# A change to a kernel

A Trainium2 kernel in Tile. Each change is traced through the code before it is run; then its result is given, and at the end why.

## The inputs

From the reference program:

~~~python
D_MODEL = 1024
BATCH = 1
SEQ = 2048
DEPTH = 1
D_MIX = D_MODEL
DN_WIDTH = D_MIX // 2
DN_HEADS = 4
DN_HEAD_DIM = DN_WIDTH // DN_HEADS
CONV_K = 4
DN_CHUNK = 64
SGU_WIDTH = D_MIX - DN_WIDTH
SGU_GROUPS = 4
SGU_GROUP_DIM = SGU_WIDTH // SGU_GROUPS
SGU_CHUNK = 128
IN_COLS = 4 * DN_WIDTH + 2 * DN_HEADS + 2 * SGU_WIDTH
MOE_GROUPS = 8
EXPERTS_PER_GROUP = 8
N_EXPERTS = MOE_GROUPS * EXPERTS_PER_GROUP
TOP_K = 2
D_EXPERT = D_MODEL // 2
MOE_BLOCK = 128
DEEPNORM_ALPHA = (2.0 * DEPTH) ** 0.25
DEEPNORM_BETA = (8.0 * DEPTH) ** -0.25
LN_EPS = 1e-5
RMS_EPS = 1e-6
kernel_name = "hybrid_deltanet_sgu_hmoe_deepnorm"
_first_inputs = setup_inputs
_narrow_inputs = setup_inputs
~~~

The reference program's inputs, by name, type and shape:

~~~text
x: float32 [1, 2048, 1024]
w_in: float32 [1, 1024, 3080]
conv_w: float32 [1, 4, 1536]
a_log: float32 [1, 4]
dt_bias: float32 [1, 4]
dn_norm_w: float32 [1, 128]
sgu_ln_g: float32 [1, 512]
sgu_ln_b: float32 [1, 512]
w_spatial: float32 [1, 4, 128, 128]
b_spatial: float32 [1, 4, 128]
w_out: float32 [1, 1024, 1024]
ln1_g: float32 [1, 1024]
ln1_b: float32 [1, 1024]
w_router_group: float32 [1, 1024, 8]
b_router_group: float32 [1, 8]
w_router_expert: float32 [1, 1024, 64]
b_router_expert: float32 [1, 64]
w_gate: float32 [1, 64, 1024, 512]
w_up: float32 [1, 64, 1024, 512]
w_down: float32 [1, 64, 512, 1024]
ln2_g: float32 [1, 1024]
ln2_b: float32 [1, 1024]
~~~

## The kernel

This version passes the check below. Parts that the changes do not touch are left out, as marked.

~~~python
import math
from contextlib import ExitStack
import numpy as np
import concourse.bass as bass
import concourse.tile as tile
from concourse import mybir
from concourse.masks import make_identity
F32 = mybir.dt.float32
FR = mybir.dt.float32r
BF = mybir.dt.bfloat16
I32 = mybir.dt.int32
U32 = mybir.dt.uint32
AF = mybir.ActivationFunctionType
OP = mybir.AluOpType
AX = mybir.AxisListType
PSUM = bass.MemoryType.PSUM
P = 128
D = 1024
S = 2048
NT = S // P
CH = 512
NCH = S // CH
TPC = CH // P
H = 4
KD = D // P
NE = 64
DE = 512
# ... lines 28 to 34 stand in the diff
    return ap.to_broadcast(shape)
def chain(*gens):
    for g in gens:
        yield from g
class Threads:
    def __init__(self):
        self.t = 0.0
        self.side = []
    def add(self, gen, prio, delay=0):
        s = [prio, self.t + delay, gen, True]
        self.side.append(s)
        self.side.sort(key=lambda x: x[0])
# ... lines 47 to 78 left out
class K:
    def __init__(self, tc, ins, out, scr):
        self.tc, self.nc, self.i, self.out, self.scr = tc, tc.nc, ins, out, scr
    def split(self, hi, lo, src):
        nc = self.nc
        nc.scalar.activation(hi, src, AF.Copy)
        nc.vector.tensor_tensor(lo, src, hi.bitcast(F32), OP.subtract)
    def mm3(self, out, xh, xl, wh, wl, start, stop):
        nc = self.nc
        nc.tensor.matmul(out, xh, wh, start=start, stop=False)
        nc.tensor.matmul(out, xh, wl, start=False, stop=False)
        nc.tensor.matmul(out, xl, wh, start=False, stop=stop)
    def consts(self, pool):
        nc = self.nc
        self.ident = pool.tile([P, P], F32, name="ident")
# ... lines 94 to 96 left out
    def rpow(self, out, in_, w):
        self.nc.gpsimd.tensor_tensor(out, in_, self.half[:, :w], OP.pow)
    def mixer(self, base, keep, moe_load):
        tc, nc, I = self.tc, self.nc, self.i
        ident = self.ident
        hb = [P, H, P]
        CB = 16
# ... lines 104 to 109 left out
        def pool(ctx, name, bufs, side, space=None):
            kw = {"space": space} if space is not None else {}
            return ctx.enter_context(tc.tile_pool(name=name, bufs=bufs, side=side, reuse_waits="tile", **kw))
        fp = pool(right, "m_f", 4, "right")
        tp = pool(right, "m_t", 2, "right")
        sp = pool(right, "m_s", 2, "right")
        psall = ExitStack()
        psb = pool(psall, "m_pb", 4, "left", PSUM)
        psd = pool(psall, "m_pd", 4, "left", PSUM)
        cp = pool(left, "m_c", 1, "left")
# ... lines 120 to 128 left out
        def rows(v):
            return bc(v.unsqueeze(2), hb)
# ... lines 131 to 136 left out
            def load(f):
                while f.next_load < len(f.src) and f.next_load < f.next_split + f.depth:
                    ap, n, width, dst = f.src[f.next_load]
                    r = f.wp.tile([P, f.width], F32, tag="raw", bufs=f.depth, name="wr")
                    rv = r[:, :n * width].rearrange("p (k n) -> p k n", k=n)
                    nc.sync.dma_start(rv, ap)
                    f.raw.append(rv)
                    f.next_load += 1
            def split(f):
                ap, n, width, dst = f.src[f.next_split]
                if dst is None:
                    hi = f.wp.tile([P, f.width], FR, tag="hi", bufs=f.parts, name="whi")[:, :n * width].rearrange("p (k n) -> p k n", k=n)
                    lo = f.wp.tile([P, f.width], FR, tag="lo", bufs=f.parts, name="wlo")[:, :n * width].rearrange("p (k n) -> p k n", k=n)
                else:
                    hi, lo = dst()
                f.load()
                self.split(hi, lo, f.raw.pop(0))
                f.out.append((hi, lo))
                f.next_split += 1
                f.load()
            def get(f):
                f.next_get += 1
                while f.next_split < min(f.limit, f.next_get + f.ahead):
                    f.split()
                return f.out.pop(0)
        GV = [(0, 4), (4, 4)]
        def xtile():
            return (xp.tile([P, 2, CH], FR, tag="xh", name="xh"), xp.tile([P, 2, CH], FR, tag="xl", name="xl"))
# ... lines 165 to 179 left out
        nc.gpsimd.affine_select(tri, ones, pattern=[[1, P]], compare_op=OP.is_ge, fill=0.0,
                                base=0, channel_multiplier=-1)
        gts = cp.tile([P, P], F32, name="gts")
        nc.gpsimd.affine_select(gts, ones, pattern=[[-1, P]], compare_op=OP.is_gt, fill=0.0,
                                base=0, channel_multiplier=1)
# ... lines 185 to 191 left out
        nc.sync.dma_start(sgg, I["sgu_g"])
        sgb = cp.tile([P, H], F32, name="sgb")
        nc.sync.dma_start(sgb, I["sgu_b"])
        dnw = cp.tile([P, 1], F32, name="dnw")
        nc.sync.dma_start(dnw, I["dn_w"])
        wsT = cp.tile(hb, F32, name="wsT")
# ... lines 198 to 204 stand in the diff
        id16 = cp.tile([P, CB, CB], F32, name="id16")
        hpos = cp.tile([P, 16], F32, name="hpos")
        carry = cp.tile([P, 12, 3], F32, name="carry")
        St = [sp.tile(hb, F32, name=f"S{z}", bufs=1) for z in range(2)]
# ... lines 209 to 215 stand in the diff
            nc.vector.memset(hpos, 0.5)
            for b in (16, 32, 64):
                t = cp.tile([P, P], F32, name=f"blk{b}")
                tv = t.rearrange("p (a c) -> p a c", c=b)
                nc.gpsimd.affine_select(tv, ones.rearrange("p (a c) -> p a c", c=b),
                                        pattern=[[-b, P // b], [0, b]], compare_op=OP.is_ge,
# ... lines 222 to 230 left out
            nc.gpsimd.affine_select(id16, bc(ones[:, 0:1].unsqueeze(2), [P, CB, CB]), pattern=[[1, CB], [-1, CB]],
                                    compare_op=OP.is_equal, fill=0.0, base=0, channel_multiplier=0)
            nc.scalar.activation(alog, alog, AF.Exp)
        def setup_cst():
            pr = psd.tile([P, 512], F32, tag="dn", name="prs")
            nc.tensor.matmul(pr, ones, wsT.rearrange("p g t -> p (g t)"), start=True, stop=True)
            for g in range(H):
# ... lines 238 to 247 stand in the diff
        def four(lhsT, rhs, name):
            p = psd.tile(hb, F32, tag="dn", name=name)
            for h in range(H):
                nc.tensor.matmul(p[:, h, :], lhsT(h), rhs(h), start=True, stop=True)
            return p
        def tfour(src, name):
            p = psd.tile(hb, F32, tag="dn", name=name)
# ... lines 255 to 269 left out
        def tokmajor(o, width, fin):
            ps = [psb.tile([P, 512], F32, tag="big", name="pz") for _ in range(TPC)]
            for k in range(KD):
                xpiece(o, k // 2)
                if k % 4 == 0:
                    hi, lo = o.feed.get()
# ... lines 276 to 282 left out
        def chmajor(o, fin, last=False):
# ... lines 284 to 287 left out
            ps = psb.tile([P, 512], F32, tag="big", name="pm")
# ... lines 289 to 379 left out
                mv = sp.tile([P, H, 2], F32, tag="mv", bufs=4, name="mv")
                for g in range(H):
                    st = sp.tile([P, 6], F32, tag="st", name="st")
                    nc.vector.bn_stats(st, o.vg[t][:, g * P:(g + 1) * P])
                    nc.vector.bn_aggr(mv[:, g, :], st)
                rs = sp.tile([P, H], F32, tag="rs", bufs=4, name="rs")
# ... lines 386 to 424 left out
            pg = psd.tile([P, 512], F32, tag="dn", name="pg")
# ... lines 426 to 438 left out
                pd = psd.tile([P, 512], F32, tag="dn", name="pd")
# ... lines 440 to 453 left out
            rk = o.rk = sp.tile(sh, F32, tag="rk", name="rk", bufs=1)
# ... lines 455 to 496 left out
            pr = sp.tile([P, CB, CB], F32, tag="pr", name="pr", bufs=1)
# ... lines 498 to 559 left out
                    T = fp.tile(hb, F32, tag="T", name="T")
# ... lines 561 to 589 left out
        def scan(o):
# ... lines 591 to 601 left out
            for t in range(TPC):
# ... lines 603 to 605 left out
                R = tp.tile(hb, F32, tag="R", bufs=1, name="R")
# ... lines 607 to 630 left out
        run = Threads()
# ... lines 632 to 645 left out
        cp2 = pool(base, "o_c", 1, "left")
        yp = pool(base, "o_y", 4, "left")
        wp2 = pool(base, "o_w", 2, "left")
        bp2 = pool(base, "o_b", 2, "left")
        sp2 = pool(base, "o_s", 1, "left")
        g1 = cp2.tile([P, D], F32, name="g1")
        nc.sync.dma_start(g1, I["ln1_g"].partition_broadcast(P))
        b1 = cp2.tile([P, D], F32, name="b1")
        nc.sync.dma_start(b1, I["ln1_b"].partition_broadcast(P))
        wr = cp2.tile([P, KD, 72], F32, name="wr")
        nc.sync.dma_start(wr, I["w_r"])
        br = cp2.tile([P, 72], F32, name="br")
# ... lines 658 to 667 stand in the diff
        nc.gpsimd.affine_select(lts, onesb, pattern=[[1, P]], compare_op=OP.is_gt, fill=0.0,
                                base=0, channel_multiplier=-1)
        eacc = cp2.tile([P, NE], BF, name="eacc")
        nc.vector.memset(eacc, 0.0)
        scat = []
        def ytile(kp, n):
            return lambda: (yp.tile([P, 2, CH], FR, tag="yh", name="yh").rearrange("p a (b n) -> p (a b) n", n=n),
                            yp.tile([P, 2, CH], FR, tag="yl", name="yl").rearrange("p a (b n) -> p (a b) n", n=n))
        units = [(c, 0, TPC) for c in range(NCH - 1)] + [(NCH - 1, t, 2) for t in range(0, TPC, 2)]
        pcs = []
        for c, t0, nt in units:
# ... lines 679 to 690 left out
        def main_c(o, side):
            c, t0, nt = o.unit
            kp, halves = 1024 // (nt * P), 1 if nt == TPC else 2
            o.xr, o.ln, o.done, yy = [], 0, 0, []
            o.st = sp2.tile([P, TPC, 2, 6], F32, tag="st", name="st2")
            def residual(t):
                rows_of.append((o, t))
                if len(rows_of) > NXR:
                    v, z = rows_of[-1 - NXR]
                    run.until(lambda: v.done > z)
                tt = c * TPC + t0 + t
                o.xr.append(bp2.tile([P, D], F32, tag="xr", bufs=NXR, name="xr"))
                nc.sync.dma_start(o.xr[t], I["x"][tt * P:(tt + 1) * P, :])
            for z in range(0, 2, halves):
                ps = [[psb.tile([P, 512], F32, tag="big", name="po2") for _ in range(halves)] for _ in range(nt)]
# ... lines 706 to 734 left out
        def norm(o):
            c, t0, nt = o.unit
            mv = sp2.tile([P, TPC, 2], F32, tag="mv", name="mv2")
            rs = sp2.tile([P, 2, TPC], F32, tag="rs", name="rs2")
            for t in range(nt):
                for z in range(2):
                    if z == 1 or nt < TPC:
                        nc.vector.bn_stats(o.st[:, t, z, :], o.xr[t][:, z * 512:(z + 1) * 512])
                nc.vector.bn_aggr(mv[:, t, :], o.st[:, t])
            nc.vector.tensor_scalar(rs[:, 0, :nt], mv[:, :nt, 1], LN_EPS, None, op0=OP.add)
            self.rpow(rs[:, 0, :nt], rs[:, 0, :nt], nt)
            yield 0, 1000
            nc.vector.scalar_tensor_tensor(rs[:, 1, :nt], mv[:, :nt, 0], -1.0, rs[:, 0, :nt], OP.mult, OP.mult)
            for t in range(nt + 1):
                if t < nt:
                    nc.scalar.activation(o.xr[t], o.xr[t], AF.Identity, bias=rs[:, 1, t:t + 1], scale=rs[:, 0, t:t + 1])
                if t > 0:
                    xr = o.xr[t - 1]
                    nc.vector.tensor_tensor(xr, xr, g1, OP.mult)
                    (nc.gpsimd if t % 2 else nc.vector).tensor_tensor(xr, xr, b1, OP.add)
                    o.ln = t
                yield 0, 700
        def logits(o):
            c, t0, nt = o.unit
            t0 += c * TPC
            o.pl = psd.tile([P, TPC, 72], F32, tag="dn", name="pl")
            for t, xr in enumerate(o.xr):
# ... lines 762 to 764 left out
                for z in range(2):
                    pt = tfour(lambda k: xr[:, (4 * z + k) * P:(4 * z + k + 1) * P], "pt")
                    nc.scalar.activation(hT[:, 4 * z:4 * z + 4, :], pt, AF.Copy)
                yield 880, 2500
                nc.sync.dma_start(self.scr["h"][(t0 + t) * P:(t0 + t + 1) * P, :], xr)
                o.done = t + 1
                for k in range(KD):
                    nc.tensor.matmul(o.pl[:, t, :], hT[:, k, :], wr[:, k, :], start=k == 0, stop=k == KD - 1)
                yield 1000, 0
        def route(o):
# ... lines 775 to 781 stand in the diff
            o = O()
            o.unit, o.before = unit, before
            if u == 2:
                run.finish(prev.sc)
                run.finish(*prev.outs)
                right.close()
                moe_load()
                keep["ring"] = {i: [] for i in range(2)}
                loads = [lambda i=i, k=k: keep["ring"][i].append(self.load1(i, k)) for i in range(2) for k in range(12)]
            run.main(main_c(o, run.add))
            before = o
# ... lines 793 to 804 stand in the diff
            return sp.tile([P, TPC, n], dt, tag=tag, name=tag)[:, :T]
        gm, gi = s3(8, "gm"), s3(8, "gi", U32)
        for t in range(T):
            nc.vector.max(gm[:, t, :], lg[:, t, 0:8])
            nc.vector.max_index(gi[:, t, :], gm[:, t, :], lg[:, t, 0:8])
        yield 0, 500
# ... lines 811 to 831 left out
        ee = s3(2, "ee")
# ... lines 833 to 844 left out
        pp = psd.tile([P, T, NE], F32, tag="dn", name="pp2")
        for t in range(T):
            nc.tensor.matmul(pp[:, t, :], lts, EB[:, t, :], start=True, stop=False)
            for v in range(t):
                nc.tensor.matmul(pp[:, t, :], onesb, EB[:, v, :], start=False, stop=False)
            nc.tensor.matmul(pp[:, t, :], onesb, eacc, start=False, stop=True)
        for t in range(T):
            nc.vector.tensor_tensor(eacc, eacc, EB[:, t, :], OP.add)
        pg = s3(1, "pg")
# ... lines 854 to 868 stand in the diff
        nc.vector.tensor_reduce(po[:, :, 0:1], E1, AX.X, OP.add)
        nc.vector.tensor_tensor(E2, E2, pp, OP.mult)
        nc.vector.tensor_reduce(po[:, :, 1:2], E2, AX.X, OP.add)
        yield 0, 500
# ... lines 873 to 895 stand in the diff
                scat.append(ins)
# ... lines 897 to 991 stand in the diff
            wrow = cp.tile([P, 12], F32, name="wrow")
            nc.gpsimd.iota(wrow, pattern=[[1, 12]], base=0, channel_multiplier=12, allow_small_or_imprecise_dtypes=True)
            nc.vector.tensor_tensor(bl, bl, el, OP.add)
            nc.vector.tensor_scalar(li, el, float(NE), float(S * NE), op0=OP.is_ge, op1=OP.mult)
# ... lines 996 to 1024 stand in the diff
                    i, k = todo.pop(0)
                    seg[i].ws.append(load1(i, k))
                    held[0] += 1
            def split():
                if queue:
                    i, k = queue.pop(0)
# ... lines 1031 to 1041 stand in the diff
                g.xh = tp.tile([P, KD, P], FR, tag="xh", name="exh")
                g.xl = tp.tile([P, KD, P], FR, tag="xl", name="exl")
                for z in range(2):
                    pt = ps_t.tile([P, 4, P], F32, tag="tr", name="ept")
                    for k in range(4):
# ... lines 1047 to 1055 stand in the diff
                    g.pu = ps_g.tile([P, DE], F32, tag="gu", name="pu3")
                hi_, lo_ = g.parts[k]
                self.mm3(g.pg, g.xh[:, k, :], g.xl[:, k, :], hi_[:, :DE], lo_[:, :DE], k == 0, k == KD - 1)
                self.mm3(g.pu, g.xh[:, k, :], g.xl[:, k, :], hi_[:, DE:], lo_[:, DE:], k == 0, k == KD - 1)
            def hidden(g):
                g.sg = tp.tile([P, DE], F32, tag="sg", name="sg")
                nc.scalar.activation(g.sg, g.pg, AF.Silu)
                nc.vector.tensor_tensor(g.sg, g.sg, g.pu, OP.mult)
            def hidden_t(g):
                if g is None:
                    return
                pt = ps_t.tile([P, 4, P], F32, tag="tr", name="hpt")
                for k in range(4):
# ... lines 1069 to 1082 stand in the diff
                if g is None:
# ... lines 1084 to 1182 stand in the diff
                    self.mixer(base, keep, lambda: self.ring(ring))
# ... lines 1184 to 1197 stand in the diff
    x = a["x"][0]
    o["x"] = x
    o["xT"] = x.T.reshape(KD, P, NCH, CH).transpose(2, 1, 0, 3)
    w = a["w_in"][0]
    order = np.r_[512:1024, 1024:1536, 0:512, 1536:2048, 2056:2568]
    o["w_q"] = w[:, order].reshape(KD, P, 20, P).transpose(2, 1, 0, 3)
    order = np.r_[2048:2056, 2568:3080]
    o["w_v"] = w[:, order].reshape(KD, P, 2, 260).transpose(2, 1, 0, 3)
    order = np.r_[512:1024, 1024:1536, 0:512]
# ... lines 1207 to 1217 left out
    dn = a["w_down"][0].reshape(NE, DE // P, P, D)
    o["w_e"] = np.concatenate([gu, dn], 1).transpose(0, 2, 1, 3)
    return {k: np.ascontiguousarray(v) for k, v in o.items()}
_IN_ORDER = ["x", "xT", "w_q", "w_v", "conv_w", "w_sp", "b_sp", "sgu_g", "sgu_b", "dn_w", "a_log", "dt_b", "w_out",
             "ln1_g", "ln1_b", "ln2_g", "ln2_b", "w_r", "b_r", "w_e"]
def kernel(**inputs):
    import concourse.bacc as _bacc
    from concourse.bass_utils import run_bass_kernel_spmd as _run
# ... lines 1226 to 1237 stand in the diff
~~~

## The check

Each version is built for the chip and then run in the instruction-level simulator with its race detector on. The run must end, and the outputs must be finite and agree with the reference within bounds. A version can fail by a data race, a semaphore race, a deadlock, NaN or inf, wrong values, a read of memory that it has not written, or a refusal by the build. The simulator fills memory that was never written with NaN and refuses most reads of bytes that still belong to an earlier tile. Tile gives a tile its slot at its first write; tiles of one tag take their slots in the order in which the code first writes them, while other ready work may be reordered; a deadlock over slots is found when the kernel is built.

## Change 1, to the kernel above

~~~diff
--- before.py
+++ after.py
@@ -28,7 +28,10 @@
 ALPHA = 2.0 ** 0.25
 LN_EPS = 1e-5
 RMS_EPS = 1e-6
-ORDER = [g * 8 + j for j in range(8) for g in range(8)]
+NF = 4
+NBIG = 5
+RUN = (NE - NF - NBIG) // NBIG
+BLOCKS = NF + NBIG * (RUN + 2)
 NR = 24
 SENT = 4096
 def bc(ap, shape):
@@ -198,7 +201,6 @@
         nc.sync.dma_start(wsT, I["w_sp"])
         cst = cp.tile(hb, F32, name="cst")
         nc.sync.dma_start(cst.rearrange("p g t -> p (g t)"), I["b_sp"].partition_broadcast(P))
-        zero = cp.tile([P, 512], F32, name="zero")
         fill = cp.tile([P, 512], I32, name="fill")
         blk = {P: ones}
         bm = {}
@@ -209,7 +211,6 @@
         def setup():
             nc.gpsimd.affine_select(wsT, wsT, pattern=[[0, H], [1, P]], compare_op=OP.is_ge, fill=0.0,
                                     base=0, channel_multiplier=-1)
-            nc.gpsimd.memset(zero, 0.0)
             nc.gpsimd.memset(fill, SENT)
             nc.vector.memset(carry, 0.0)
             nc.vector.memset(St[0], 0.0)
@@ -238,10 +239,6 @@
                 nc.vector.scalar_tensor_tensor(cst[:, g, :], pr[:, g * P:(g + 1) * P], sgb[:, g:g + 1], cst[:, g, :],
                                                OP.mult, OP.add)
         prefills = []
-        zb = bc(zero.unsqueeze(1), [P, 4, 512])
-        pv = self.out[:S, :].rearrange("(p r) c -> p (r c)", p=P)
-        for z in range(8):
-            prefills.append((pv[:, z * 2048:(z + 1) * 2048], zb))
         tv = self.scr["tab"].rearrange("(p r) c -> p (r c)", p=P)
         for z in range(2):
             prefills.append((tv[:, z * 2048:(z + 1) * 2048], bc(fill.unsqueeze(1), [P, 4, 512])))
@@ -658,10 +655,11 @@
         nc.sync.dma_start(br, I["b_r"].partition_broadcast(P))
         io64 = cp2.tile([P, NE], F32, name="io64")
         nc.gpsimd.iota(io64, pattern=[[1, NE]], base=0, channel_multiplier=0, allow_small_or_imprecise_dtypes=True)
-        tok = cp2.tile([P, NT], I32, name="tok")
-        nc.gpsimd.iota(tok, pattern=[[P, NT]], base=0, channel_multiplier=1)
-        tokm = cp2.tile([P, NT], F32, name="tokm")
-        nc.gpsimd.iota(tokm, pattern=[[P, NT]], base=-SENT, channel_multiplier=1, allow_small_or_imprecise_dtypes=True)
+        rec = cp2.tile([P, NT, 2, 4], I32, name="rec")
+        nc.gpsimd.iota(rec[:, :, :, 0], pattern=[[P, NT], [0, 2]], base=0, channel_multiplier=1)
+        nc.gpsimd.iota(rec[:, :, :, 2], pattern=[[2 * P, NT], [1, 2]], base=0, channel_multiplier=2)
+        for j in range(2):
+            nc.vector.memset(rec[:, :, j, 3].bitcast(F32), ALPHA if j == 0 else 0.0)
         onesb = cp2.tile([P, P], BF, name="onesb")
         nc.vector.memset(onesb, 1.0)
         lts = cp2.tile([P, P], BF, name="lts")
@@ -775,7 +773,7 @@
             c, t0, nt = o.unit
             lg = sp2.tile([P, TPC, 72], F32, tag="lg", name="lg")[:, :nt]
             nc.vector.tensor_tensor(lg, o.pl[:, :nt], bc(br.unsqueeze(1), [P, nt, 72]), OP.add)
-            yield from self.route(c * TPC + t0, lg, sp2, psd, io64, tok, tokm, onesb, lts, eacc, scat)
+            yield from self.route(c * TPC + t0, lg, sp2, psd, io64, rec, onesb, lts, eacc, scat)
         prev.sc = run.add(chain(attn(prev), scan(prev)), 0)
         before = None
         for u, unit in enumerate(units):
@@ -793,12 +791,71 @@
         while loads:
             loads.pop(0)()
         run.finish()
+        self.plan(keep, sp2, cp2, psd, io64, onesb, lts, eacc)
+        psall.close()
+    def plan(self, keep, sp, cp, psd, io64, onesb, lts, eacc):
+        nc = self.nc
+        LB = BLOCKS - NF
+        per = [P, NBIG, RUN + 2]
+        code = cp.tile(per, F32, name="pcode")
+        nc.gpsimd.iota(code[:, :, :RUN], pattern=[[RUN, NBIG], [1, RUN]], base=0, channel_multiplier=0,
+                       allow_small_or_imprecise_dtypes=True)
+        nc.gpsimd.iota(code[:, :, RUN:], pattern=[[1, NBIG], [0, 2]], base=1000, channel_multiplier=0,
+                       allow_small_or_imprecise_dtypes=True)
+        base = cp.tile(per, F32, name="pbase")
+        nc.gpsimd.iota(base[:, :, :RUN + 1], pattern=[[0, NBIG], [0, RUN + 1]], base=0, channel_multiplier=NE,
+                       allow_small_or_imprecise_dtypes=True)
+        nc.gpsimd.iota(base[:, :, RUN + 1:], pattern=[[0, NBIG], [0, 1]], base=P * NE, channel_multiplier=NE,
+                       allow_small_or_imprecise_dtypes=True)
+        ecol = cp.tile([NE, P], BF, name="ecol")
+        nc.gpsimd.iota(ecol, pattern=[[0, P]], base=0, channel_multiplier=1, allow_small_or_imprecise_dtypes=True)
+        ep = cp.tile([NE, 1], F32, name="ep")
+        nc.gpsimd.iota(ep, pattern=[[0, 1]], base=0, channel_multiplier=1, allow_small_or_imprecise_dtypes=True)
+        other = cp.tile([NE, 1], F32, name="other")
+        nc.vector.tensor_scalar(other, ep, float(NF), None, op0=OP.is_ge)
         pc = psd.tile([P, NE], F32, tag="dn", name="pc")
         nc.tensor.matmul(pc, onesb, eacc, start=True, stop=True)
-        nc.vector.tensor_scalar(keep["nb"], pc, 127.0, None, op0=OP.add)
-        nc.sync.dma_start(keep["slots"], self.scr["tab"][0:P * NE, :].rearrange("(p e) c -> p e c", e=NE))
-        psall.close()
-    def route(self, t0, lg, sp, psd, io64, tok, tokm, onesb, lts, eacc, scat):
+        pcc = psd.tile([NE, 1], F32, tag="dn", name="pcc")
+        nc.tensor.matmul(pcc, eacc, onesb[:, 0:1], start=True, stop=True)
+        key = cp.tile([P, NE], F32, name="pkey")
+        nc.vector.scalar_tensor_tensor(key, pc, float(NE), io64, OP.mult, OP.subtract)
+        top = cp.tile([P, 8], F32, name="ptop")
+        nc.vector.max(top, key[:, NF:])
+        kc = cp.tile([NE, 1], F32, name="kc")
+        nc.vector.scalar_tensor_tensor(kc, pcc, float(NE), ep, OP.mult, OP.subtract)
+        fl = cp.tile([NE, 2], F32, name="fl")
+        nc.vector.tensor_scalar(fl[:, 1:2], kc, top[:NE, NBIG - 1:NBIG], None, op0=OP.is_ge)
+        nc.vector.tensor_tensor(fl[:, 1:2], fl[:, 1:2], other, OP.mult)
+        nc.vector.tensor_tensor(fl[:, 0:1], other, fl[:, 1:2], OP.subtract)
+        flb = cp.tile([NE, 2], BF, name="flb")
+        nc.vector.tensor_copy(flb, fl)
+        pr = psd.tile([NE, 2], F32, tag="dn", name="prk")
+        nc.tensor.matmul(pr, lts[:NE, :NE], flb, start=True, stop=True)
+        rk = cp.tile([NE, 2], F32, name="rk")
+        nc.vector.scalar_tensor_tensor(rk[:, 0:1], pr[:, 0:1], 1.0, fl[:, 0:1], OP.add, OP.mult)
+        nc.vector.scalar_tensor_tensor(rk[:, 1:2], pr[:, 1:2], 1001.0, fl[:, 1:2], OP.add, OP.mult)
+        cc = cp.tile([NE, 1], F32, name="cc")
+        nc.vector.scalar_tensor_tensor(cc, rk[:, 0:1], -1.0, rk[:, 1:2], OP.add, OP.add)
+        hit = cp.tile([NE, LB], BF, name="phit")
+        flat = "p a b -> p (a b)"
+        nc.vector.tensor_scalar(hit, code[:NE].rearrange(flat), cc, None, op0=OP.is_equal)
+        pp = psd.tile([P, LB], F32, tag="dn", name="pperm")
+        nc.tensor.matmul(pp, ecol, hit, start=True, stop=True)
+        nc.vector.tensor_copy(keep["perm"], pp[0:1, :])
+        nc.vector.tensor_tensor(keep["rows"][:, NF:], pp, base.rearrange(flat), OP.add)
+        nb, ov = cp.tile([P, NE], I32, name="nb"), keep["ov"]
+        nc.vector.tensor_scalar(nb, pc, 127.0, None, op0=OP.add)
+        nc.vector.tensor_scalar(nb, nb, 7, None, op0=OP.arith_shift_right)
+        nc.vector.tensor_copy(ov, nb)
+        nc.vector.tensor_scalar(keep["big"], key, top[:, NBIG - 1:NBIG], None, op0=OP.is_ge)
+        nc.vector.memset(keep["big"][:, :NF], 0.0)
+        nc.vector.tensor_scalar(ov, ov, -1.0, None, op0=OP.add)
+        nc.vector.tensor_tensor(ov, ov, keep["big"], OP.subtract)
+        nc.vector.tensor_scalar(ov, ov, 0.0, None, op0=OP.max)
+        t = cp.tile([P, 1], F32, name="nov")
+        nc.vector.tensor_reduce(t, ov, AX.X, OP.add)
+        nc.vector.tensor_copy(keep["n"], t)
+    def route(self, t0, lg, sp, psd, io64, rec, onesb, lts, eacc, scat):
         tc, nc = self.tc, self.nc
         T = lg.shape[1]
         def s3(n, tag, dt=F32):
@@ -854,15 +911,13 @@
         nc.vector.tensor_reduce(pg, ex, AX.X, OP.add)
         nc.vector.reciprocal(pg, pg)
         yield 500, 500
-        w2 = s3(2, "w2")
         r = s3(1, "r")
+        w2 = rec[:, t0:t0 + T, :, 1].bitcast(F32)
         nc.vector.tensor_scalar(r, d, 1.0, None, op0=OP.add)
         nc.vector.reciprocal(r, r)
-        nc.vector.tensor_tensor(w2[:, :, 0:1], r, pg, OP.mult)
-        nc.vector.tensor_tensor(w2[:, :, 1:2], d, w2[:, :, 0:1], OP.mult)
-        rec = sp.tile([P, TPC, 2, 4], I32, tag="rec", bufs=2, name="rec")[:, :T]
-        nc.vector.tensor_copy(rec[:, :, :, 0], bc(tok[:, t0:t0 + T].unsqueeze(2), [P, T, 2]))
-        nc.vector.tensor_copy(rec[:, :, :, 1].bitcast(F32), w2)
+        nc.vector.tensor_tensor(r, r, pg, OP.mult)
+        nc.vector.tensor_copy(w2[:, :, 0:1], r)
+        nc.vector.tensor_tensor(w2[:, :, 1:2], d, r, OP.mult)
         yield 0, 500
         po = s3(2, "po")
         nc.vector.tensor_tensor(E1, E1, pp, OP.mult)
@@ -873,23 +928,13 @@
         row = sp.tile([P, TPC, 2], I32, tag="row", bufs=2, name="row")[:, :T]
         rowv = s3(2, "rowv", I32)
         nc.vector.scalar_tensor_tensor(rowv, po, float(NE), ee, OP.mult, OP.add)
-        key, cf = s3(2, "key"), s3(2, "cf")
-        nc.vector.tensor_scalar(key, po, float(P), float(NE), op0=OP.is_ge, op1=OP.mult)
-        nc.vector.tensor_tensor(key, key, ee, OP.add)
-        nc.vector.tensor_tensor(cf[:, :, 0:1], key[:, :, 0:1], key[:, :, 1:2], OP.is_lt)
-        nc.vector.tensor_scalar(cf[:, :, 1:2], cf[:, :, 0:1], -1.0, 1.0, op0=OP.mult, op1=OP.add)
         yield 0, 500
-        tt = slice(t0, t0 + T)
-        nc.vector.scalar_tensor_tensor(rec[:, :, :, 2], cf[:, :, ::-1], float(S), bc(tokm[:, tt].unsqueeze(2), [P, T, 2]), OP.mult, OP.add)
-        nc.vector.tensor_scalar(rec[:, :, :, 2], rec[:, :, :, 2], SENT, None, op0=OP.add)
-        nc.vector.tensor_tensor(key, cf[:, :, ::-1], bc(tokm[:, tt].unsqueeze(2), [P, T, 2]), OP.mult)
-        nc.vector.tensor_scalar(rec[:, :, :, 3], key, float(SENT), None, op0=OP.add)
         for t in range(T):
             for j in range(2):
                 nc.gpsimd.tensor_copy(row[:, t, j:j + 1], rowv[:, t, j:j + 1])
                 ins = nc.gpsimd.indirect_dma_start(
                     out=self.scr["tab"], out_offset=bass.IndirectOffsetOnAxis(ap=row[:, t, j:j + 1].bitcast(U32), axis=0),
-                    in_=rec[:, t, j, :], in_offset=None)
+                    in_=rec[:, t0 + t, j, :], in_offset=None)
                 ins = getattr(ins, "ins", ins)
                 for other in scat:
                     tc.declare_no_dep(ins, other, reason="a row of the table belongs to one expert and one position")
@@ -897,95 +942,57 @@
     def phase3(self, ctx, keep):
         tc, nc, I = self.tc, self.nc, self.i
         LEAD = 3
+        NX = 3
+        NL = 33
+        NU = 6
         cp = ctx.enter_context(tc.tile_pool(name="p3c", bufs=1))
         wp = ctx.enter_context(tc.tile_pool(name="p3w", bufs=LEAD + 1))
         tp = ctx.enter_context(tc.tile_pool(name="p3t", bufs=2))
-        sp = ctx.enter_context(tc.tile_pool(name="p3s", bufs=4))
         ps_g = ctx.enter_context(tc.tile_pool(name="p3pg", bufs=4, space=PSUM))
         ps_d = ctx.enter_context(tc.tile_pool(name="p3pd", bufs=2, space=PSUM))
         ps_t = ctx.enter_context(tc.tile_pool(name="p3pt", bufs=2, space=PSUM))
         ident = self.ident
-        slots, nb = keep["slots"], keep["nb"]
-        NX = 3
-        NL = 33
-        NU = 6
-        g2 = cp.tile([P, D], F32, name="g2")
-        nc.sync.dma_start(g2, I["ln2_g"].partition_broadcast(P))
-        b2 = cp.tile([P, D], F32, name="b2")
-        nc.sync.dma_start(b2, I["ln2_b"].partition_broadcast(P))
         XG = [cp.tile([P, D], F32, name=f"XG{z}") for z in range(NX)]
         for z in range(NX):
             nc.vector.memset(XG[z], 0.0)
-        order = ORDER
-        sums = self.out[:S, :]
+        tix = cp.tile([P, BLOCKS + NU, 4], I32, name="tix")
+        lists = [cp.tile([P, NL + 1, 13], I32, name=f"lists{z}") for z in range(2)]
+        scatters = []
         def ioff(ap):
             return bass.IndirectOffsetOnAxis(ap=ap.bitcast(U32), axis=0)
-        def gather(xg, idx):
-            nc.gpsimd.indirect_dma_start(out=xg, out_offset=None, in_=self.scr["h"], in_offset=ioff(idx[:, 0:1]),
-                                         bounds_check=S - 1, oob_is_err=False)
-        scatters, gathers = [], []
-        def order_free(ins, i, others, every):
-            for j, other in others:
-                if every or (i - j) % 8:
-                    tc.declare_no_dep(ins, other, reason="other rows")
-        def start_f(i, xg, idx):
-            f = tp.tile([P, D], F32, tag="f", name="f", bufs=3)
-            nc.scalar.activation(f, xg, AF.Copy, scale=ALPHA)
-            if i is None or i >= 8:
-                ins = nc.gpsimd.indirect_dma_start(out=f, out_offset=None, in_=sums, in_offset=ioff(idx[:, 3:4]),
-                                                   bounds_check=S - 1, oob_is_err=False)
-                if i is not None:
-                    ins = getattr(ins, "ins", ins)
-                    order_free(ins, i, scatters, False)
-                    gathers.append((i, ins))
-            return f
-        def transp(xg):
-            a = tp.tile([P, KD, P], FR, tag="xh", name="exh")
-            b = tp.tile([P, KD, P], FR, tag="xl", name="exl")
-            for z in range(2):
-                pt = ps_t.tile([P, 4, P], F32, tag="tr", name="ept")
-                for k in range(4):
-                    nc.tensor.transpose(pt[:, k, :], xg[:, (4 * z + k) * P:(4 * z + k + 1) * P], ident)
-                zs = slice(4 * z, 4 * z + 4)
-                self.split(a[:, zs, :], b[:, zs, :], pt)
-            return a, b
-        lists = [cp.tile([P, NL + 1, 13], I32, name=f"lists{z}") for z in range(2)]
-        tix = cp.tile([P, 2 * NU + 1, 4], I32, name="tix")
-        nov = cp.tile([P, 1], I32, name="nov")
-        def table(ix, ls):
-            nc.gpsimd.indirect_dma_start(out=ix, out_offset=None, in_=self.scr["tab"], in_offset=ioff(ls[:, 12:13]),
+        def table(i, rows):
+            nc.gpsimd.indirect_dma_start(out=tix[:, i, :], out_offset=None, in_=self.scr["tab"], in_offset=ioff(rows),
                                          bounds_check=S * NE - 1, oob_is_err=False)
         def further():
-            ov = cp.tile([P, NE], F32, name="ov")
+            ov = keep["ov"]
             cum = [cp.tile([P, NE], F32, name=f"cum{z}") for z in range(2)]
-            nc.vector.tensor_scalar(nb, nb, 7, None, op0=OP.arith_shift_right)
-            nc.vector.tensor_copy(ov, nb)
-            nc.vector.tensor_scalar(ov, ov, -1.0, 0.0, op0=OP.add, op1=OP.max)
             src = ov
             for z in range(6):
                 d, n = cum[z % 2], 1 << z
                 nc.vector.tensor_copy(d[:, :n], src[:, :n])
                 nc.vector.tensor_tensor(d[:, n:], src[:, n:], src[:, :NE - n], OP.add)
                 src = d
-                yield
-            nc.vector.tensor_copy(nov, src[:, NE - 1:NE])
             el = cp.tile([P, NL + 1], F32, name="el")
             bl = cp.tile([P, NL + 1], F32, name="bl")
+            bb = cp.tile([P, NL + 1], F32, name="bb")
             li = cp.tile([P, NL + 1], F32, name="li")
             nc.gpsimd.iota(li, pattern=[[1, NL + 1]], base=0, channel_multiplier=0, allow_small_or_imprecise_dtypes=True)
+            io = cp.tile([P, NE], F32, name="io")
+            nc.gpsimd.iota(io, pattern=[[1, NE]], base=0, channel_multiplier=0, allow_small_or_imprecise_dtypes=True)
             for z in range(0, NL + 1, 8):
                 n = min(8, NL + 1 - z)
+                zz = slice(z, z + n)
                 t = tp.tile([P, 512], F32, tag="lt", name="lt", bufs=1).rearrange("p (l e) -> p l e", e=NE)[:, :n]
                 full = [P, n, NE]
-                nc.vector.tensor_tensor(t, bc(src.unsqueeze(1), full), bc(li[:, z:z + n].unsqueeze(2), full), OP.is_le)
-                yield
-                nc.vector.tensor_reduce(el[:, z:z + n], t, AX.X, OP.add)
-                yield
+                nc.vector.tensor_tensor(t, bc(src.unsqueeze(1), full), bc(li[:, zz].unsqueeze(2), full), OP.is_le)
+                nc.vector.tensor_reduce(el[:, zz], t, AX.X, OP.add)
                 nc.vector.tensor_tensor(t, t, bc(ov.unsqueeze(1), full), OP.mult)
-                yield
-                nc.vector.tensor_reduce(bl[:, z:z + n], t, AX.X, OP.add)
-                yield
+                nc.vector.tensor_reduce(bl[:, zz], t, AX.X, OP.add)
+                nc.vector.tensor_tensor(t, bc(io.unsqueeze(1), full), bc(el[:, zz].unsqueeze(2), full), OP.is_equal)
+                nc.vector.tensor_tensor(t, t, bc(keep["big"].unsqueeze(1), full), OP.mult)
+                nc.vector.tensor_reduce(bb[:, zz], t, AX.X, OP.add)
             nc.vector.scalar_tensor_tensor(bl, bl, -1.0, li, OP.mult, OP.add)
+            nc.vector.tensor_tensor(bl, bl, bb, OP.add)
             pt64 = cp.tile([P, 1], F32, name="pt64")
             nc.gpsimd.iota(pt64, pattern=[[0, 1]], base=P * NE, channel_multiplier=NE, allow_small_or_imprecise_dtypes=True)
             nc.vector.scalar_tensor_tensor(bl, bl, float(P * NE), bc(pt64, [P, NL + 1]), OP.mult, OP.add)
@@ -996,29 +1003,35 @@
             nc.vector.tensor_tensor(lists[0][:, :, 12], bl, li, OP.add)
             nc.vector.scalar_tensor_tensor(lists[0][:, :, :12], bc(el.unsqueeze(2), [P, NL + 1, 12]), float(P * 12),
                                            bc(wrow.unsqueeze(1), [P, NL + 1, 12]), OP.mult, OP.add)
-            nc.vector.memset(tix, SENT)
-            for l in range(2 * NU):
-                table(tix[:, l, :], lists[0][:, l, :])
-                yield
+            nc.vector.memset(tix[:, BLOCKS:, :], SENT)
         we = I["w_e"].rearrange("e p k n -> (e p k) n")
         def load1(i, k):
-            if i < NE:
+            if i < NF:
                 return self.load1(i, k)
             r = self.rp.tile([P, D], F32, tag="raw", name="er")
-            nc.gpsimd.indirect_dma_start(out=r, out_offset=None, in_=we, in_offset=ioff(lists[0][:, i - NE, k:k + 1]),
-                                         bounds_check=NE * P * 12 - 1, oob_is_err=False)
+            if i < BLOCKS:
+                if k == 0:
+                    expert[0] = nc.values_load(keep["perm"][0:1, i - NF:i - NF + 1], engines=[mybir.EngineType.SP],
+                                               min_val=0, max_val=NE - 1)
+                nc.sync.dma_start(r, I["w_e"][bass.ds(expert[0], 1), :, k, :].rearrange("a p n -> (a p) n"))
+            else:
+                nc.gpsimd.indirect_dma_start(out=r, out_offset=None, in_=we, in_offset=ioff(lists[0][:, i - BLOCKS, k:k + 1]),
+                                             bounds_check=NE * P * 12 - 1, oob_is_err=False)
             return r
-        def sl(i):
-            return slots[:, order[i], :] if i < NE else tix[:, i - NE, :]
+        expert = [None]
         class Seg:
             pass
-        def run(lo, hi, ring, extra=iter(())):
-            seg = {}
+        def run(lo, hi, ring):
+            seg, todo = {}, []
             for i in range(lo, hi):
                 g = seg[i] = Seg()
-                g.i, g.idx, g.ws, g.parts = i, sl(i), list(ring.get(i, ())), []
-            todo = [(i, k) for i in range(lo, hi) for k in range(len(seg[i].ws), 12)]
-            held = [sum(len(g.ws) for g in seg.values())]
+                g.i, g.idx, g.parts = i, tix[:, i, :], []
+                again = NF <= i < BLOCKS and (i - NF) % (RUN + 2) == RUN + 1
+                g.ws = seg[i - 1].ws if again else list(ring.get(i, ()))
+                g.keeps = NF <= i < BLOCKS and (i - NF) % (RUN + 2) == RUN
+                if not again:
+                    todo += [(i, k) for k in range(len(g.ws), 12)]
+            held = [sum(len(v) for v in ring.values())]
             queue = [(i, k) for i in range(lo, hi) for k in range(KD)]
             def loads():
                 while todo and held[0] < NR:
@@ -1031,11 +1044,17 @@
                     hi_, lo_ = wp.tile([P, D], FR, tag="hi", name="ehi"), wp.tile([P, D], FR, tag="lo", name="elo")
                     self.split(hi_, lo_, seg[i].ws[k])
                     seg[i].parts.append((hi_, lo_))
-                    held[0] -= 1
+                    if not seg[i].keeps:
+                        held[0] -= 1
                     loads()
+            def slots(g):
+                if g is not None:
+                    i = g.i
+                    table(i, keep["rows"][:, i:i + 1] if i < BLOCKS else lists[0][:, i - BLOCKS, 12:13])
             def rows(g):
                 if g is not None:
-                    gather(XG[g.i % NX], g.idx)
+                    nc.gpsimd.indirect_dma_start(out=XG[g.i % NX], out_offset=None, in_=self.scr["h"],
+                                                 in_offset=ioff(g.idx[:, 0:1]), bounds_check=S - 1, oob_is_err=False)
             def transp(g):
                 if g is None:
                     return
@@ -1047,9 +1066,10 @@
                         nc.tensor.transpose(pt[:, k, :], XG[g.i % NX][:, (4 * z + k) * P:(4 * z + k + 1) * P], ident)
                     zs = slice(4 * z, 4 * z + 4)
                     self.split(g.xh[:, zs, :], g.xl[:, zs, :], pt)
-            def sums_so_far(g):
+            def residual(g):
                 if g is not None:
-                    g.f = start_f(g.i if g.i < NE else None, XG[g.i % NX], g.idx)
+                    g.f = tp.tile([P, D], F32, tag="f", name="f", bufs=3)
+                    nc.scalar.activation(g.f, XG[g.i % NX], AF.Identity, scale=g.idx[:, 3:4].bitcast(F32))
             def gate_up(g, k):
                 if k == 0:
                     g.pg = ps_g.tile([P, DE], F32, tag="gu", name="pg3")
@@ -1069,14 +1089,14 @@
                     nc.tensor.transpose(pt[:, k, :], g.sg[:, k * P:(k + 1) * P], ident)
                 g.hT = tp.tile([P, 4, P], F32, tag="hT", name="hT3")
                 nc.scalar.activation(g.hT, pt, AF.Copy)
-                g.pd, g.st = [], sp.tile([P, 2, 6], F32, tag="st", name="st3")
+                g.pd = []
             def down(g, z):
                 if g is None:
                     return
                 g.pd.append(ps_d.tile([P, 512], F32, tag="dn", name="epd"))
                 for k in range(4):
                     nc.tensor.matmul(g.pd[z], g.hT[:, k, :], g.ws[8 + k][:, z * 512:(z + 1) * 512], start=k == 0, stop=k == 3)
-                if z == 1:
+                if z == 1 and not g.keeps:
                     held[0] -= 4
                     loads()
             def weigh(g, z):
@@ -1084,99 +1104,107 @@
                     return
                 zz = slice(z * 512, (z + 1) * 512)
                 nc.vector.scalar_tensor_tensor(g.f[:, zz], g.pd[z], g.idx[:, 1:2].bitcast(F32), g.f[:, zz], OP.mult, OP.add)
-                nc.vector.bn_stats(g.st[:, z, :], g.f[:, zz])
                 if z == 1:
-                    g.mv = sp.tile([P, 2], F32, tag="mv", name="mv3")
-                    nc.vector.bn_aggr(g.mv, g.st)
-                    g.rs = sp.tile([P, 2], F32, tag="rs", name="rs3")
-                    nc.vector.tensor_scalar(g.rs[:, 0:1], g.mv[:, 1:2], LN_EPS, None, op0=OP.add)
-                    self.rpow(g.rs[:, 0:1], g.rs[:, 0:1], 1)
-            def bias(g):
-                if g is not None:
-                    nc.vector.scalar_tensor_tensor(g.rs[:, 1:2], g.mv[:, 0:1], -1.0, g.rs[:, 0:1], OP.mult, OP.mult)
-            def norm(g):
-                if g is None:
-                    return
-                g.o = tp.tile([P, D], F32, tag="o", name="o3")
-                nc.scalar.activation(g.o, g.f, AF.Identity, bias=g.rs[:, 1:2], scale=g.rs[:, 0:1])
-                nc.gpsimd.tensor_tensor(g.o, g.o, g2, OP.mult)
-                nc.gpsimd.tensor_tensor(g.o, g.o, b2, OP.add)
-            def store(g):
-                if g is None:
-                    return
-                last = sp.tile([P, 1], I32, tag="last", name="last")
-                nc.vector.tensor_scalar(last, g.idx[:, 3:4], S, None, op0=OP.is_lt)
-                nc.vector.copy_predicated(g.f, bc(last, [P, D]), g.o)
-                ins = nc.gpsimd.indirect_dma_start(out=self.out, out_offset=ioff(g.idx[:, 2:3]), in_=g.f, in_offset=None,
-                                                   bounds_check=2 * S - 1, oob_is_err=False)
-                if g.i < NE:
+                    ins = nc.gpsimd.indirect_dma_start(out=self.scr["y"], out_offset=ioff(g.idx[:, 2:3]), in_=g.f,
+                                                       in_offset=None, bounds_check=2 * S - 1, oob_is_err=False)
                     ins = getattr(ins, "ins", ins)
-                    order_free(ins, g.i, scatters, True)
-                    order_free(ins, g.i, gathers, True)
-                    scatters.append((g.i, ins))
+                    for other in scatters:
+                        tc.declare_no_dep(ins, other, reason="a row belongs to one slot")
+                    scatters.append(ins)
             loads()
-            rows(seg[lo])
-            rows(seg.get(lo + 1))
+            for j in range(4):
+                slots(seg.get(lo + j))
+            for j in range(2):
+                rows(seg.get(lo + j))
             transp(seg[lo])
             for _ in range(LEAD):
                 split()
-            for i in range(lo, hi + 2):
-                g, before, behind, nxt = (seg.get(j) for j in (i, i - 1, i - 2, i + 1))
-                late = before is not None and before.i >= NE
+            for i in range(lo, hi + 1):
+                g, before, nxt = (seg.get(j) for j in (i, i - 1, i + 1))
                 for k in range(KD):
                     split()
-                    next(extra, None)
                     if k == 0:
-                        norm(behind)
-                    if k == 3:
-                        store(behind)
-                    if k == 3 and late:
-                        sums_so_far(before)
-                    if k == 4:
-                        rows(seg.get(i + 2))
+                        residual(g)
+                    if k == 1:
+                        slots(seg.get(i + 4))
                     if k == 2:
                         hidden_t(before)
-                        if g is not None and g.i < NE:
-                            sums_so_far(g)
+                        rows(seg.get(i + 2))
                     if k in (3, 4):
                         down(before, k - 3)
-                        if k == 4 and not late:
-                            weigh(before, 0)
+                    if k in (4, 5):
+                        weigh(before, k - 4)
                     if k == 5:
                         transp(nxt)
-                        if not late:
-                            weigh(before, 1)
-                    if k == 6 and late:
-                        weigh(before, 0)
-                        weigh(before, 1)
-                    if k == 7:
-                        bias(before)
                     if g is not None:
                         gate_up(g, k)
                 if g is not None:
                     hidden(g)
         with tc.manual_schedule():
-            run(0, NE + NU, keep["ring"], further())
+            run(0, BLOCKS, keep["ring"])
         reg = nc.alloc_registers("blocks")
-        nc.regs_load(reg, nov[0:1, 0:1])
+        nc.regs_load(reg, keep["n"][0:1, 0:1])
         n = nc.snap(reg, min_val=0, max_val=32)
+        with tc.If(n > 0):
+            with tc.manual_schedule():
+                scatters.clear()
+                further()
+                run(BLOCKS, BLOCKS + NU, {})
         with tc.If(n > NU):
-            with tc.manual_schedule():
-                run(NE + NU, NE + 2 * NU, {})
-        with tc.If(n > 2 * NU):
-            l = 2 * NU
-            with tc.For_i(l, n, 1):
+            with tc.For_i(NU, n, 1):
                 with tc.manual_schedule():
-                    table(tix[:, l, :], lists[0][:, l, :])
-                    run(NE + l, NE + l + 1, {})
+                    scatters.clear()
+                    nc.vector.tensor_copy(lists[1][:, :1], lists[0][:, NU:NU + 1])
+                    nc.vector.tensor_copy(lists[0][:, :1], lists[1][:, :1])
+                    run(BLOCKS, BLOCKS + 1, {})
                     nc.vector.tensor_copy(lists[1], lists[0])
                     nc.vector.tensor_copy(lists[0][:, :NL], lists[1][:, 1:])
+    def norm2(self, ctx):
+        tc, nc, I = self.tc, self.nc, self.i
+        cp = ctx.enter_context(tc.tile_pool(name="p4c", bufs=1))
+        yp = ctx.enter_context(tc.tile_pool(name="p4y", bufs=6))
+        sp = ctx.enter_context(tc.tile_pool(name="p4s", bufs=4))
+        g2 = cp.tile([P, D], F32, name="g2")
+        nc.sync.dma_start(g2, I["ln2_g"].partition_broadcast(P))
+        b2 = cp.tile([P, D], F32, name="b2")
+        nc.sync.dma_start(b2, I["ln2_b"].partition_broadcast(P))
+        y = self.scr["y"].rearrange("(t j) d -> t j d", j=2)
+        def stats(t):
+            f = yp.tile([P, 2, D], F32, tag="y", name="y4")
+            nc.sync.dma_start(f, y[t * P:(t + 1) * P])
+            o = f[:, 0, :]
+            nc.vector.tensor_tensor(o, o, f[:, 1, :], OP.add)
+            st, rs = sp.tile([P, 2, 6], F32, tag="st", name="st4"), sp.tile([P, 2], F32, tag="rs", name="rs4")
+            for z in range(2):
+                nc.vector.bn_stats(st[:, z, :], o[:, z * 512:(z + 1) * 512])
+            mv = sp.tile([P, 2], F32, tag="mv", name="mv4")
+            nc.vector.bn_aggr(mv, st)
+            nc.vector.tensor_scalar(rs[:, 0:1], mv[:, 1:2], LN_EPS, None, op0=OP.add)
+            self.rpow(rs[:, 0:1], rs[:, 0:1], 1)
+            return t, f, mv, rs
+        def apply(t, f, mv, rs):
+            o, q = f[:, 0, :], f[:, 1, :]
+            nc.vector.scalar_tensor_tensor(rs[:, 1:2], mv[:, 0:1], -1.0, rs[:, 0:1], OP.mult, OP.mult)
+            nc.scalar.activation(q, o, AF.Identity, bias=rs[:, 1:2], scale=rs[:, 0:1])
+            nc.vector.tensor_tensor(q, q, g2, OP.mult)
+            (nc.vector if t == NT - 1 else nc.gpsimd).tensor_tensor(q, q, b2, OP.add)
+            nc.scalar.dma_start(self.out[t * P:(t + 1) * P, :], q)
+        with tc.manual_schedule():
+            last = None
+            for t in range(NT):
+                v = stats(t)
+                if last is not None:
+                    apply(*last)
+                last = v
+            apply(*last)
     def run(self):
         tc = self.tc
         with ExitStack() as ctx:
             cp = ctx.enter_context(tc.tile_pool(name="base", bufs=1, side="left"))
             self.consts(cp)
-            keep = {"nb": cp.tile([P, NE], I32, name="nb"), "slots": cp.tile([P, NE, 4], I32, name="slots")}
+            keep = {"perm": cp.tile([1, BLOCKS - NF], I32, name="perm"), "rows": cp.tile([P, BLOCKS], I32, name="rows"),
+                    "ov": cp.tile([P, NE], F32, name="ov"), "big": cp.tile([P, NE], F32, name="big"),
+                    "n": cp.tile([P, 1], I32, name="n")}
             ring = ExitStack()
             with ExitStack() as base:
                 with tc.manual_schedule():
@@ -1184,14 +1212,14 @@
             with ExitStack() as c3:
                 self.phase3(c3, keep)
             ring.close()
+            with ExitStack() as c4:
+                self.norm2(c4)
     def ring(self, ctx):
         self.rp = ctx.enter_context(self.tc.tile_pool(name="p3r", bufs=NR, side="right", reuse_waits="tile"))
     def load1(self, i, k):
         r = self.rp.tile([P, D], F32, tag="raw", name="er")
-        self.nc.sync.dma_start(r, self.i["w_e"][ORDER[i], :, k, :])
+        self.nc.sync.dma_start(r, self.i["w_e"][i, :, k, :])
         return r
-    def load(self, i):
-        return [self.load1(i, k) for k in range(12)]
 def layout(inputs):
     a = {k: np.asarray(v) for k, v in inputs.items()}
     o = {}
@@ -1226,12 +1254,13 @@
     arrays = layout(inputs)
     nc = _bacc.Bacc("TRN2", target_bir_lowering=False, num_devices=1)
     ins = {k: nc.dram_tensor("in_" + k, v.shape, F32, kind="ExternalInput").ap() for k, v in arrays.items()}
-    out = nc.dram_tensor("out_0", (2 * S, D), F32, kind="ExternalOutput").ap()
+    out = nc.dram_tensor("out_0", (S, D), F32, kind="ExternalOutput").ap()
     with tile.TileContext(nc) as tc:
         scr = {"yT": tc.dram_tile([NCH, P, KD, CH], F32, name="scr_yT"),
                "h": tc.dram_tile([S, D], F32, name="scr_h"),
+               "y": tc.dram_tile([2 * S, D], F32, name="scr_y"),
                "blk": [tc.dram_tile([TPC * H, 8, 16, 16], F32, name=f"scr_blk{z}") for z in range(3)],
                "tab": tc.dram_tile([S * NE, 4], I32, name="scr_tab")}
         K(tc, ins, out, scr).run()
     r = _run(nc, [{"in_" + k: v for k, v in arrays.items()}], core_ids=[0])
-    return r.results[0]["out_0"][S:].reshape(1, S, D)
+    return r.results[0]["out_0"].reshape(1, S, D)
~~~

### Trace

1. The diff, hunk by hunk:
 - Constants: `NF = 4`, `NBIG = 5`, `RUN = (64-4-5)//5 = 11`, `BLOCKS = 4 + 5*13 = 69`; `ORDER` goes.
 - Mixer: `zero` and the eight zero prefills of `out` go; the two `tab` prefills stay.
 - `tok`, `tokm` become the persistent `rec` [P,16,2,4] I32.
 - The `route` call passes `rec`.
 - `plan` is new. It uses four "dn" PSUM tiles and writes `keep["perm"]`, `["rows"]`, `["ov"]`, `["big"]`, `["n"]`.
 - `route`: the weights go straight into `rec`, and `key`/`cf` go.
 - `phase3`: `tix` is now [P,75,4] and is filled by `table`; the bulk load of `slots` goes.
 - `load1`: runtime expert index through `values_load`.
 - `run`: `again`/`keeps` share weights; new `slots`, `residual` and `weigh` with a scatter into `scr["y"]`.
 - Overflow runs sit under `tc.If` and `For_i`.
 - `norm2` is new, reads `scr["y"]` and writes `out`.
 - `run`: `keep` gets new tiles. `kernel`: `out` is (S, D), and `scr_y` is new.

2. Constants. `LB = 65`, which is 5 runs of 13: eleven ordinary experts, then the same big expert twice. 55 ordinary + 5 big + 4 fixed = 64 experts, so each expert is covered.

3. `rec`. Field 0 is `128*tile + p`, the token. Field 2 is `256*tile + 2p + j`, that is `2*token + j`. Field 3 is ALPHA for j = 0 and 0.0 for j = 1. Field 1 comes from `w2`. All four are written before the scatter `in_=rec[:, t0 + t, j, :]`. Every token yields two rows of `scr["y"]`, and `norm2` sums both, giving ALPHA*h once plus both expert terms. The algebra holds.

4. `plan` operands. `pcc` is `eacc.T @ onesb[:,0:1]`, [64,1]. `pc` is [128,64]. `lts[:NE,:NE]` with `flb` gives a strict count of earlier flags. For an ordinary expert `rk0 = r+1`, `rk1 = 0`, so `cc = r`. For a big one `rk0 = 0`, `rk1 = 1001 + r`, so `cc = 1000 + r`. For a fixed one `cc = -1`, which matches no code. `ecol` holds 0..63, exact in BF16, and each column of `hit` has one 1, so `pp` is the expert number. Four PSUM tiles `pc`, `pcc`, `prk`, `pperm` fill four slots, with no fifth request. Only VectorE reads them, never GpSimd. Nothing fails here.

5. The rows of the table. `base` is `64*p` in the first twelve columns of each run, and `8192 + 64*p` in the last. The sum is written by `nc.vector.tensor_tensor(keep["rows"][:, NF:], pp, base.rearrange(flat), OP.add)`, which writes columns 4..68. Which line writes columns 0..3?

6. The readers of `rows`. `slots` does `table(i, keep["rows"][:, i:i + 1] if i < BLOCKS else ...)`. The first call is `run(0, BLOCKS, keep["ring"])`, so lo = 0, and `for j in range(4): slots(seg.get(lo + j))` reads columns 0, 1, 2 and 3. A middle block, i = 30, reads column 30, which is written. The last, i = 68, reads column 68, also written.

7. Search for a writer of columns 0..3. The tile is created in `run` as `"rows": cp.tile([P, BLOCKS], I32, name="rows")`, without a memset. `plan` names it once, with `[:, NF:]`. No other added line names `keep["rows"]`. Unprinted lines are unchanged from the earlier version, whose `keep` held only `nb`, `slots` and `ring`, so none of them can write this tile. `base` and `code` are 65 columns wide and belong to blocks 4 and up. The fixed blocks would need `64*p + i`, and no iota for that exists. The suspicion does not close: the first four table gathers take their 128 offsets from SBUF bytes that were never written.

8. Could old data stand there? Pool "base" is opened first with bufs=1 and holds these tiles throughout, so the bytes keep the simulator's NaN fill. The `bounds_check=S * NE - 1, oob_is_err=False` does not help: it judges the value after the unwritten offset is read. If the row were skipped, `tix[:, 0, :]` would keep its old bytes, since its only memset covers `tix[:, BLOCKS:, :]`. Then `rows(seg[0])` would read `g.idx[:, 0:1]`, and `residual` would scale with `g.idx[:, 3:4]`.

9. Weight ring. Block 15 keeps, block 16 is `again` and shares the list `seg[15].ws`. `held` falls by 8 at the splits of block 16 and by 4 at its second `down`. While 15 and 16 hold 12, 12 remain for block 17, whose first split comes at k = 5 of block 16. No stall over NR = 24. `todo` runs k = 0 first for each block, so `expert[0]` is set before its k = 1..11 loads.

10. `weigh` has `g.pd[z]` made at k = 3, 4 and used at k = 4, 5; `g.f` is made at k = 0 of its own block, three bufs for two live. `XG` has three buffers: `rows(i+2)` at k = 2 of i overwrites that of i-1, whose transposes and residual were issued before, and Tile orders it.

11. Overflow: `bl` gets `+ bb`, so a big expert's first overflow block starts at position 256, agreeing with `ov = nb - 1 - big`. `li` supplies the out-of-range row. The `If` and the loop rest on `keep["n"]`, which is written in `plan`.

12. Space: phase 3 loses `g2`, `b2` (8 KiB) and the "o" tag (8 KiB) and gains about 1 KiB in `tix`. `norm2` needs 48 KiB + 8 KiB once the ring is closed. No build refusal shows.

13. Weighing. The planning arithmetic, the ring counts and the output sum hold. One fault is certain on every schedule and every input: `keep["rows"][:, :4]` has no writer, and the first instructions of `run(0, BLOCKS, ...)` use it as gather offsets. The forecast is a read of never-written memory at the first `slots(seg[0])`; wrong values in `g.f` would only be the later sign of the same fault.

Verdict before the run: it reads memory that it has not written, or goes out of bounds (chance of passing: 4 in 100).

### Result

The version read memory that it had not written, or went out of bounds.

~~~text
RuntimeError: Attempt to read data for sbuf tensor rows_75 (id: 9) accessed memory that's uninitialized
~~~

## Trying a fix

Step 7 found this fault: `rows_75` in the message is the tile named "rows", and columns 0 to 3 have no writer although `slots` reads them first. A repair must supply `64 * p + i` there, best in `plan`, beside the write of columns 4 to 68.

~~~diff
--- before.py
+++ after.py
@@ -843,4 +843,5 @@
         nc.tensor.matmul(pp, ecol, hit, start=True, stop=True)
         nc.vector.tensor_copy(keep["perm"], pp[0:1, :])
+        nc.gpsimd.iota(keep["rows"][:, :NF], pattern=[[1, NF]], base=0, channel_multiplier=NE)
         nc.vector.tensor_tensor(keep["rows"][:, NF:], pp, base.rearrange(flat), OP.add)
         nb, ov = cp.tile([P, NE], I32, name="nb"), keep["ov"]
~~~

The iota writes `64 * p + i` as int32 into the four columns, and the existing add fills the other 65, so all 69 are written before the first gather. No tile is added. The risk is a fault further on that the first one hid: the `values_load` of `perm`, the shared weights of the big experts, the overflow blocks under `tc.If`, or `norm2`. None shows in the printed code, so a pass is likelier than not. Chance of passing: 77 in 100.

The patched version passed the check.

The run confirms that the unwritten columns were the only fault the check could find; the patched version was not run on a chip. The patch cures the fault: `iota` supplies the true table rows `64 * p + i`, and it takes back nothing of what the change set out to do. The same line would also serve in `phase3` before the first `slots`. The pass does not show whether the blocks under `tc.If` were entered.

## Why change 1 failed

The rule that decides the case is that every column is written before it is read; it comes from the check, and the missing writer from the code. Before the change the first 64 blocks needed no offsets into the table: one DMA filled all of `keep["slots"]` from it, and only the overflow blocks gathered by offsets, from `lists`.

By the code a chip would be harmed too (not run): leftover bytes would serve as offsets. `bounds_check` only limits their range, so blocks 0 to 3 would take wrong table entries or leave `tix` unwritten.

The trace in hindsight. Steps 5 to 7 decided it: the write from `NF:`, the reads from column 0, and the search for another writer. Step 7 has false words: "No other added line names `keep["rows"]`". The added line in `slots` names it too, as a reader, which step 6 quotes; there is no other writer, so the finding stands. Step 1 lists the bulk load of `slots` under `phase3`; the removed DMA stood at the end of `mixer`, which does not touch the finding. The other counts hold when redone: RUN 11, BLOCKS 69, LB 65, four "dn" tiles, 48 KiB for the six "y" slots. Step 7 also rests on left-out lines being unchanged, an inference that the message supports. The patched version, which adds one line, settles within the check the doubts closed in steps 3, 4, 9, 10 and 12, and that of step 11 as far as its blocks were entered.

To carry over. When a change adds a tile or alters who writes it, compare the ranges of all its writers with those of its readers. Special blocks at an edge, such as the columns `:NF` here, are easy to miss.
